# A change to a kernel

A Trainium2 kernel in raw Bass. Each change is traced through the code before it is run; then its result is given, and at the end why.

## The inputs

From the reference program:

~~~python
D_MODEL = 1024
BATCH = 1
SEQ = 256
DEPTH = 2
N_MIXERS = 2
N_A_LAYERS = (DEPTH + 1) // 2
N_B_LAYERS = DEPTH // 2
EPS = 1e-6
HG_HEADS = 6
HG_KDIM = 128
HG_VDIM = 128
HG_CHUNK = 64
HG_F = HG_HEADS * HG_KDIM
HG_V = HG_HEADS * HG_VDIM
MLA_HEADS = 6
MLA_Q_LORA = 384
MLA_KV_LORA = 256
MLA_NOPE = 128
MLA_ROPE = 64
MLA_QK = MLA_NOPE + MLA_ROPE
MLA_VDIM = 128
ROPE_THETA = 10000.0
Q_BLOCK = 128
MEM_LEN = 256
MEM_HEADS = 4
MEM_HDIM = 64
MEM_W = MEM_HEADS * MEM_HDIM
MIX_W = 768
OUT_W = MIX_W + MEM_W
HG_IN_W = 2 * HG_F + 2 * HG_V + MEM_W
MLA_IN_W = MLA_Q_LORA + MLA_KV_LORA + MLA_ROPE + MEM_W
D_FF = 2816
CONV_W = 3
DEPTH_2 = 1
CHUNK = 64
D_PLE = 256
D_CONV = 512
CONV_WIDTH = 31
N_HEADS_GLA = 4
D_GLA_K = 256
D_GLA_V = 512
HEAD_K = D_GLA_K // N_HEADS_GLA
HEAD_V = D_GLA_V // N_HEADS_GLA
GATE_RANK = 16
GATE_TAU = 16.0
D_MIX = D_CONV + D_GLA_V
D_IN = 2 * D_CONV + 2 * D_GLA_K + 2 * D_GLA_V + GATE_RANK
_drawn_inputs = setup_inputs
def setup_inputs(seed=0):
    out = dict(first_inputs(seed))
    for name, value in second_inputs(seed + 1).items():
        if name != "x":
            out[name + "_2"] = value
    return out
def setup_inputs(seed=0):
    import zlib
    import numpy as np
    out = dict(_drawn_inputs(seed))
    spreads = {}
    factors = {'mix_norm_g': 3.113,
     'mem_norm_g': 8.0,
     'mem_q_norm_g': 8.0,
     'mem_k_norm_g': 8.0,
     'conv_b': 2.706,
     'hg_out_norm_g': 4.366,
     'mla_qa_norm_g': 8.0,
     'mla_kva_norm_g': 8.0,
     'mla_q_norm_g': 8.0,
     'mla_k_norm_g': 8.0,
     'ffn1_norm_2': 3.646,
     'conv_b_2': 17.719,
     'conv_ln_g_2': 128.215,
     'conv_ln_b_2': 200.0,
     'gate_b_2': 5.132,
     'gla_norm_2': 31.392,
     'ffn2_norm_2': 27.147,
     'ple_norm_2': 200.0,
     'ffn_norm_g': 3.608,
     'mix_norm_2': 3.178,
     'gate_w_up_2': 2.836,
     'p_2': 4.297,
     'ple_w_gate_2': 6.14,
     'ple_w_proj_2': 4.305}
    for name, (base, spread) in spreads.items():
        noise = np.random.default_rng([zlib.crc32(name.encode()), seed]).standard_normal(out[name].shape)
        drawn = base * np.exp(spread * noise) if base else spread * noise
        out[name] = __import__('jax').numpy.asarray(drawn.astype(out[name].dtype))
    for name, factor in factors.items():
        out[name] = (out[name] * factor).astype(out[name].dtype)
    return out
~~~

## The kernel

This version passes the check below. Parts that the changes do not touch are left out, as marked.

~~~python
from contextlib import ExitStack
import numpy as np
import concourse.bass as bass
from concourse import mybir
F32 = mybir.dt.float32
F32R = mybir.dt.float32r
BF16 = mybir.dt.bfloat16
I32 = mybir.dt.int32
U8 = mybir.dt.uint8
ALU = mybir.AluOpType
ACT = mybir.ActivationFunctionType
AX = mybir.AxisListType.X
P = 128
S = 256
T = S // P
D = 1024
KT = D // P
EPS = 1e-6
UNIT = 3072
PIECE = UNIT // 3
NC3 = UNIT // KT
SLOTS = 3
D_FF = 2816
CH = D_FF // P
FFN_UNITS = CH + 1
HEADS = 6
HW = HEADS * P
MEM_HEADS, MEM_HD, MEM_W = 4, 64, 256
# ... lines 29 to 35 left out
U_F = 0
U_MEM0 = 2
U_Q = 4
U_I = 6
U_MEM1 = 8
U_G = 10
U_OUT0 = 12
U_FFN0 = U_OUT0 + 3
U_MLA = U_FFN0 + FFN_UNITS
U_UQ = U_MLA + 3
U_UKV = U_UQ + 2
U_OUT1 = U_UKV + 1
# ... lines 48 to 50 left out
U_OUT2 = U_IN2 + 7
U_FFN3 = U_OUT2 + 3
U_PROJ = U_FFN3 + FFN_UNITS
U_GATE = U_PROJ + 1
UNITS = U_GATE + 3
SWAPPED = {U_OUT2: U_OUT2 + 2, U_OUT2 + 2: U_OUT2, U_UQ + 1: U_UKV, U_UKV: U_UQ + 1}
R_UKV, R_UQ1 = U_UQ + 1, U_UKV
# ... lines 58 to 74 left out
def extent(u, p):
    if u in (U_FFN0, U_FFN1, U_FFN2, U_FFN3):
        used = 2 * PIECE
# ... lines 78 to 84 stand in the diff
    def __init__(self, sem):
        self.sem, self.n, self.turn, self.per = sem, 0, None, 0
    def inc(self, ins):
        ins.then_inc(self.sem, 1)
        self.n += 1
        return self.n
# ... lines 91 to 97 left out
def build(nc, stream, vectors, masks, x_in, mem_in, pos_in, ple_in, fin_in, out):
    with ExitStack() as ctx:
        def sb(name, shape, dt=F32):
            return ctx.enter_context(nc.sbuf_tensor(name, shape, dt))
        sems = {}
        def sem(name):
            if name not in sems:
                sems[name] = ctx.enter_context(nc.semaphore(name))
            return sems[name]
        raw = sb("raw", [P, SLOTS, UNIT])
        w_hi = sb("w_hi", [P, SLOTS, UNIT], F32R)
        w_lo = sb("w_lo", [P, SLOTS, UNIT], F32R)
        x = sb("x", [P, T, D])
        h_both = sb("h_both", [P, KT, 2, S], F32R)
        h_hi, h_lo = h_both[:, :, 0, :], h_both[:, :, 1, :]
        y_hi = sb("y_hi", [P, KT, S], F32R)
        y_lo = sb("y_lo", [P, KT, S], F32R)
        mem_k = sb("mem_k", [P, 2, 2, S])
        mem_v = sb("mem_v", [P, 2, T, MEM_W])
# ... lines 117 to 122 stand in the diff
        arena = sb("arena", [P, 9984])
        ps = ctx.enter_context(nc.psum_tensor("ps", [P, 8, 512], F32))
# ... lines 125 to 132 left out
        def A(at, *shape):
            return room(arena, at, shape)
# ... lines 135 to 138 left out
        ident, causal, tri, ones = V("ident", 0, P), V("causal", 0, P), V("tri", 0, P), V("ones", 0, P)
        xn, junk = A(0, T, D), A(2048, T, D)
        sq_out, rb = A(7168, 4, 512), A(5632, S)
        NORM = small[:, 200:202]
# ... lines 143 to 145 left out
        mk_tok = [mem_k[:, l, :, :] for l in range(2)]
        msk_f = A(256, NM)
        tr = [A(960 + 64 * i, T, HALF) for i in range(4)]
        hq, hk = A(0, HEADS, S), A(1536, HEADS, S)
        hD, hR = A(3072, HEADS, S), A(4608, HEADS, S)
        hE = A(6144, HEADS, S)
        hA = A(7680, HEADS * T, P)
        hO = A(9216, HEADS, P)
        hv, qm0 = room(xflat, 0, (T, HW)), room(xflat, 1536, (T, MEM_W))
        ho, hsq, hg = A(3072, T, HW), A(4608, T * HEADS, P), A(0, T, HW)
# ... lines 156 to 196 left out
        rings = [sem(f"raw_loaded{i}") for i in range(SLOTS)]
        s_hi, s_lo, s_used = sem("hi_ready"), sem("lo_ready"), sem("unit_used")
        s_evac, s_chain = sem("unit_evacuated"), sem("dve_chain")
# ... lines 200 to 232 left out
        GATE_ENDS = ((0, 0, 512, 5), (0, 512, 1024, 6), (1, 0, 512, 7), (1, 512, 768, 0), (1, 768, 1024, 1))
        GLA_UNITS = ((6, 7), (4, 5, 3), (0, 1, 2))
        GLA_ORDER = [k for ks in GLA_UNITS for k in ks]
        GT_BANK, K7_BANK = (6, 4), (4, 6)
# ... lines 237 to 247 stand in the diff
            return v.rearrange("p h (b z m) -> p (h b) z m", z=2, m=m)[:, :, 1, :]
        def left(v, m):
# ... lines 250 to 252 left out
        def _(sp):
            i0 = _cols["ident"][0]
            for t in range(T):
                sp.dma_start(x[:, t, :], x_in[:, t, :]).then_inc(sem(f"x_loaded{t}"), 16)
                if t == 0:
                    sp.dma_start(ident, vectors[:, i0:i0 + P]).then_inc(sem("ident_loaded"), 16)
# ... lines 259 to 262 left out
            for a, b in ((KT, i0), (i0 + P, NV)):
                sp.dma_start(vec[:, a:b], vectors[:, a:b]).then_inc(sem("vec_loaded"), 16)
# ... lines 265 to 269 left out
            def turns(a, b):
                with sp.Fori(0, b - a) as i:
                    for s in range(SLOTS):
                        u = a * SLOTS + SLOTS + s
                        sp.wait_ge(s_lo, i * 9 + (3 * (u - SLOTS) + 3))
                        sp.dma_start(raw[:, s, :], stream[bass.ds(i * SLOTS + u, 1)].rearrange("a p n -> p (a n)"))\
                            .then_inc(rings[s], 16)
            def one(u):
                sp.wait_ge(s_lo, (u - SLOTS) * 3 + 3)
                sp.dma_start(raw[:, u % SLOTS, :], stream[SWAPPED.get(u, u)]).then_inc(rings[u % SLOTS], 16)
# ... lines 280 to 285 left out
            turns(at - 1, UNITS // SLOTS - 1)
            for u in range(UNITS // SLOTS * SLOTS, UNITS):
# ... lines 288 to 290 left out
                sp.dma_start(out[t * P:(t + 1) * P, half * 512:half * 512 + 512],
                             xn[:, t, half * 512:half * 512 + 512]).then_inc(sem("out_stored"), 16)
# ... lines 293 to 308 stand in the diff
        @block.tensor
        def _(pe):
            def pieces(u, end):
                return u * 3 + -(-end // PIECE)
            def three(o, lh, ll, rh, rl, start, stop):
                pe.matmul(o, lh, rh, start=start, stop=False, skip_group_check=True)
                pe.matmul(o, lh, rl, start=False, stop=False, skip_group_check=True)
                return pe.matmul(o, ll, rh, start=False, stop=stop, skip_group_check=True)
            def full(o, l, r, start=True, stop=True):
                return pe.matmul(o, l, r, start=start, stop=stop, skip_group_check=True)
            def rows(u, c0, n, banks, ah, al, kts=KT, width=NC3, col=0, norm=None, part=None):
                s = u % SLOTS
                for k in range(*(part or (0, kts))):
                    r = slice(k * width + c0, k * width + c0 + n)
                    if k == 0 or pieces(u, r.stop) > pieces(u, r.stop - width):
                        pe.wait_ge(s_lo, pieces(u, r.stop))
                    if norm is not None and k == 2:
                        turn_rest(norm)
                    if norm is not None:
                        pe.wait_ge(sem("hT_ready"), KT * norm + k + 1)
                    for t in range(T):
# ... lines 330 to 335 stand in the diff
                for k in range(KT):
                    r = slice(k * NC3 + j * P, k * NC3 + j * P + P)
                    if k == 0 or pieces(u, r.stop) > pieces(u, r.stop - NC3):
                        pe.wait_ge(s_lo, pieces(u, r.stop))
                    if norm is not None:
                        pe.wait_ge(sem("hT_ready"), KT * norm + k + 1)
                    m = three(o, w_hi[:, s, r], w_lo[:, s, r], h_hi[:, k, :], h_lo[:, k, :], k == 0, k == KT - 1)
                return m
# ... lines 344 to 354 left out
            def kt_major(u, ah, al, ready, banks=(0, 1, 2, 3), norm=None, units=((0, 1, 2), (3, 4, 5), (6, 7)),
                         midway=None):
                def part(k, e, s, n, start, last):
                    t, half = LAST[n]
                    tt, r = slice(t * P, (t + 1) * P), slice(e + half * 512, e + half * 512 + 512)
                    return three(ps[:, banks[2 * t + half], :], ah[:, k, tt], al[:, k, tt],
                                 w_hi[:, s, r], w_lo[:, s, r], start, last)
                for at, ks in enumerate(units):
                    s, whole = (u + at) % SLOTS, ks if at < 2 else ks[:-2]
                    for k in whole:
                        e = (k - min(ks)) * D
                        pe.wait_ge(s_lo, pieces(u + at, e + D))
# ... lines 367 to 371 left out
                    if at < 2:
                        m.then_inc(s_used, 1)
                a, b = ks[-2:]
                for half in range(2):
                    for k in (a, b):
                        e = (k - min(ks)) * D
                        if half == 0:
                            pe.wait_ge(s_lo, pieces(u + 2, e + D))
                            ready(k)
                        for n in (2 * half, 2 * half + 1):
                            m = part(k, e, s, n, False, k == b)
                            if k == b:
                                m.then_inc(s_used if n == 3 else sem("sum_ready"), 1)
# ... lines 385 to 395 left out
            def turn(i, n):
# ... lines 397 to 402 left out
                for k in range(4 * half, 4 * half + 4):
                    m = pe.transpose(xt(i, k)[:, t * P:(t + 1) * P], x[:, t, k * P:(k + 1) * P], ident)
                    if t and k % 2:
                        m.then_inc(sem("xT_ready"), 1)
# ... lines 407 to 413 stand in the diff
                def lo_at(r, j, p):
                    return 3 * (U0 + j) + p + 1 if r is None else r * 9 + (3 * (U0 + j) + p + 1)
                def up_part(j, z, k):
                    s, a = (U0 + j) % SLOTS, slice(z * PIECE + k * P, z * PIECE + k * P + P)
                    return three(ps[:, 4 + j % 3, z * S:(z + 1) * S], w_hi[:, s, a], w_lo[:, s, a],
                                 h_hi[:, k, :], h_lo[:, k, :], k == 0, k == KT - 1)
# ... lines 420 to 426 left out
                def up(r, j):
# ... lines 428 to 430 left out
                    for z in range(2):
                        pe.wait_ge(s_lo, lo_at(r, j, z))
# ... lines 433 to 444 left out
                def first_up():
                    pe.wait_ge(s_lo, lo_at(None, 0, 1))
# ... lines 447 to 456 left out
                def down(r, j):
                    s, g = (U0 + j + 1) % SLOTS, j % 3
                    pe.wait_ge(s_lo, lo_at(r, j + 1, 2))
                    pe.wait_ge(sem("g_lo_done"), n0 + j + 1 if r is None else r * 3 + (n0 + j + 1))
                    for n, (t, half) in enumerate(LAST):
                        tt = slice(t * P, (t + 1) * P)
# ... lines 463 to 465 left out
                    m.then_inc(s_used, 1)
                def last_downs():
                    for half in range(2):
                        for j in (CH - 2, CH - 1):
# ... lines 470 to 473 left out
                            for t in range(T):
                                if half == 0 and j == CH - 1:
                                    pe.wait_ge(sem(("last_lo_done", "g_lo_done")[t]), (i + 1, n0 + CH)[t])
                                tt = slice(t * P, (t + 1) * P)
# ... lines 478 to 562 left out
            def beside_memory(k):
# ... lines 564 to 567 left out
                    ma_transposes(0)
                if k == 5:
# ... lines 570 to 587 stand in the diff
                        pe.wait_ge(sem("hT_ready"), k + 1)
                        for j in range(3):
                            r = slice(k * NC3 + j * P, k * NC3 + j * P + P)
# ... lines 591 to 598 stand in the diff
                        for t in range(T):
                            if k == 0:
                                pe.wait_ge(sem("mem_factors"), t + 1)
                            m = full(ps[:, 4 + k // 2, (k % 2) * S + t * P:(k % 2) * S + (t + 1) * P],
# ... lines 603 to 605 left out
                if u == U_Q:
                    mem_keys(0)
# ... lines 608 to 614 stand in the diff
                m_ = 1 << l
                for i in range(3):
# ... lines 617 to 629 left out
            pe.wait_ge(s_evac, EV[U_Q])
# ... lines 631 to 633 left out
            pe.wait_ge(s_evac, EV[U_Q + 1])
# ... lines 635 to 638 left out
            for l in range(LEVELS):
# ... lines 640 to 644 left out
                if l in (4, 5):
                    if l == 4:
                        pe.wait_ge(s_evac, EV[HG_UNITS[2]])
                    m = rows(U_G, 0, 384, (4, 5), h_hi, h_lo, part=(4 * (l - 4), 4 * (l - 3)))
                    if l == 5:
                        m.then_inc(s_used, 1)
                elif l == 6:
                    pe.wait_ge(s_evac, EV[HG_UNITS[3]])
# ... lines 653 to 657 left out
                if l >= 2:
                    pe.wait_ge(s_evac, EV[HG_UNITS[l - 2]])
# ... lines 660 to 662 left out
                    pe.wait_ge(sem("pred_done"), 5)
                if u in (U_I, U_I + 1):
# ... lines 665 to 674 stand in the diff
                for h in range(HEADS):
                    o = ps[:, 2 * t + h // 4, (h % 4) * P:(h % 4 + 1) * P]
                    hs = slice(h * P, (h + 1) * P)
                    if t:
                        full(o, hO[:, h, :], hv[:, 0, hs], True, False)
                    m = full(o, hA[:, h * T + t, :], hv[:, t, hs], t == 0, True)
# ... lines 681 to 683 left out
            for t in range(T):
                tt = slice(t * P, (t + 1) * P)
                for k in range(4, KT):
                    r = slice(k * NC3, k * NC3 + 384)
                    pe.wait_ge(s_lo, pieces(U_G + 1, r.stop))
                    m = three(ps[:, 6 + t, 0:384], h_hi[:, k, tt], h_lo[:, k, tt], w_hi[:, s, r], w_lo[:, s, r],
                              False, k == KT - 1)
                m.then_inc(s_used if t else sem("gate_half"), 1)
            pe.wait_ge(s_evac, EV[U_G])
            ma_queries(0)
            for h in range(HEADS):
                if h == 2:
                    pe.wait_ge(s_evac, EV[U_G + 1])
# ... lines 697 to 705 left out
            def c_transposes(i0, i1):
                for i in range(i0, i1):
                    src = cq[:, :, i * P:(i + 1) * P] if i < 3 else ckv[:, :, (i - 3) * P:(i - 2) * P]
                    b, col = ((6, 0), (6, S), (7, 0), (1, 0), (1, S))[i]
# ... lines 710 to 713 left out
            rows(U_MLA, 0, 384, (2, 4), h_hi, h_lo, norm=2).then_inc(s_used, 1)
            rows(U_MLA + 1, 0, 320, (3, 1), h_hi, h_lo).then_inc(s_used, 1)
            pe.wait_ge(s_evac, EV[U_MLA])
            c_transposes(0, 3)
            rows(U_MLA + 2, 0, MEM_W, (2, 0), h_hi, h_lo).then_inc(s_used, 1)
            pe.wait_ge(s_evac, EV[U_MLA + 1])
            c_transposes(3, 5)
            ckv_hi, ckv_lo = y_hi[:, 3:5, :], y_lo[:, 3:5, :]
            def head_T(h):
# ... lines 723 to 726 left out
                for b, nope, rot in ((2, q[:, :, h * QK:h * QK + P], q[:, :, h * QK + P:(h + 1) * QK]),
                                     (3, kv[:, :, h * 256:h * 256 + P], r)):
                    for n, (src, w) in enumerate(((nope, P), (rot, ROPE))):
                        for t in range(T):
                            m = pe.transpose(ps[0:w, b, n * S + t * P:n * S + (t + 1) * P], src[:, t, :], ident)
                m.then_inc(sem("qkT_ready"), 1)
            def head_S(h):
                r = qkT[h % 2]
# ... lines 735 to 742 stand in the diff
                        tt, ss = slice(t * P, t * P + P), slice(s_ * P, s_ * P + P)
                        m = full(bank[:, n * P:(n + 1) * P], r[0:w, a, tt], r[0:w, b, ss], False, part == 1)
# ... lines 745 to 754 left out
            def head_O(h):
# ... lines 756 to 761 left out
                full(ps[:, 6 + h % 2, P:S], kv[:, 1, vs], pT[:, 2, :], False, True).then_inc(sem("mla_o_ready"), 1)
# ... lines 763 to 765 left out
            rows(U_UQ, 0, 384, (4, 5), y_hi, y_lo, 3, 768).then_inc(sem("uq_ready"), 1)
            pe.wait_ge(sem("cT_done"), 3)
            keys_values(0, (7, 1)).then_inc(sem("ukv_ready"), 1)
            pe.wait_ge(s_evac, EV[U_MLA + 2])
            rows(U_UQ, 384, 384, (6, 0), y_hi, y_lo, 3, 768).then_inc(s_used, 1)
# ... lines 771 to 773 left out
            keys_values(2, (7, 1)).then_inc(s_used, 1)
            head_T(0)
            pe.wait_ge(s_evac, EV[U_UQ])
            pe.wait_ge(sem("k_sums"), 2)
            rows(R_UQ1, 0, 384, (6, 5), y_hi, y_lo, 3, 384).then_inc(s_used, 1)
# ... lines 779 to 781 left out
            pe.wait_ge(s_evac, EV[R_UKV])
# ... lines 783 to 785 left out
            pe.wait_ge(s_evac, EV[R_UQ1])
# ... lines 787 to 860 left out
            def pair_scores(bank, lhs, rhs):
                for par in range(2):
                    r = slice(par * 64, par * 64 + 64)
                    for f in range(2):
                        for t in range(T):
                            tt = slice(t * P, (t + 1) * P)
# ... lines 867 to 870 left out
            rows(U_IN2 + 5, 0, 384, (0, 2), h_hi, h_lo).then_inc(s_used, 1)
            conv(0, 3)
            pe.wait_ge(s_evac, EV[U_IN2 + 5])
# ... lines 874 to 888 left out
            rows(U_IN2 + 6, 0, 384, (0, 1), h_hi, h_lo, part=(2, KT)).then_inc(s_used, 1)
            conv(7, 13)
            pe.wait_ge(s_evac, EV[U_IN2 + 6])
# ... lines 892 to 902 left out
            def gla_y(k):
# ... lines 904 to 918 left out
                elif at == 2:
                    pe.wait_ge(sem("ysq_done"), 4)
                    for t in range(T):
                        for i in range(4):
                            m = full(ps[:, 7, S + t:S + t + 1], csq[:, i, t * P:(t + 1) * P], ones[:, 0:1], i == 0, i == 3)
                    m.then_inc(sem("var_ready"), 1)
# ... lines 925 to 931 stand in the diff
            ffn(3)
            s = U_PROJ % SLOTS
            for k in range(2):
                pe.wait_ge(s_lo, pieces(U_PROJ, (k + 1) * D))
                for n, (t, half) in enumerate(((0, 0), (0, 1), (1, 0), (1, 1))):
                    tt = slice(t * P, (t + 1) * P)
                    r = slice(k * D + half * 512, k * D + half * 512 + 512)
# ... lines 939 to 942 left out
            m.then_inc(s_used, 1)
            pe.wait_ge(sem("hT_ready"), KT * 7 + KT)
            def gate_part(k, n):
                t, a, b, bank = GATE_ENDS[n]
                s, e, tt = (U_GATE + k // 3) % SLOTS, (k % 3) * D, slice(t * P, (t + 1) * P)
# ... lines 948 to 950 left out
            for k in range(KT):
                pe.wait_ge(s_lo, pieces(U_GATE + k // 3, (k % 3) * D + D))
# ... lines 953 to 956 left out
            for n in range(2, 5):
                if n == 4:
                    pe.wait_ge(s_evac, EV[U_PROJ])
# ... lines 960 to 963 left out
        def _(act):
            evac = Count(s_evac)
            def copy(o, i, scale=1.0):
                return act.activation(o, i, ACT.Copy, scale=scale)
            def hi(r, u, p, up_done=False):
# ... lines 969 to 976 left out
                if u >= SLOTS and (p == 2 or (p == 0 and not up_done)):
                    act.wait_ge(s_used, u - 2 if r is None else r * 3 + (u - 2))
                a = extent(u, p) if r is None else slice(p * PIECE, (p + 1) * PIECE)
                copy(w_hi[:, s, a], raw[:, s, a]).then_inc(s_hi, 1)
            def split(u):
                for p in range(3):
                    hi(None, u, p)
            def unit(u, *moves):
                split(u + 2)
                evac_only(u, *moves)
            def evac_only(u, *moves):
                act.wait_ge(s_used, u + 1)
                for move in moves[:-1]:
                    move()
                evac.inc(moves[-1]())
# ... lines 992 to 1031 left out
            def ffn(i):
# ... lines 1033 to 1035 left out
                def body(r, j):
# ... lines 1037 to 1078 left out
                    copy(y_hi[:, g, :], gg[:, g, :]).then_inc(sem("g_hi_done"), 1)
# ... lines 1080 to 1091 left out
            def mem_kT(l):
                act.wait_ge(sem("mkT_ready"), l + 1)
                copy(mem_k[:, l, :, :].rearrange("p a b -> p (a b)"), ps[:, 4 + l, :], V("mk", l)).then_inc(sem("mkT_done"), 1)
# ... lines 1095 to 1097 left out
            def mem_attention(l):
# ... lines 1099 to 1113 left out
                copy(y_hi[:, 6:8, :].rearrange("p a b -> p (a b)"), ps[:, 4, :]).then_inc(sem("ma_y_hi"), 1)
# ... lines 1115 to 1122 left out
            act.activation(memn[:, 0:4, :].rearrange("p a b -> p (a b)"), mem[:, 0, :], ACT.Square,
                           scale=D ** -0.5, accum_out=small[:, 6:7]).then_inc(sem("mss_done"), 1)
            split(U_F + 1)
            def forget(n):
                h = 3 * n
                unit(U_F + n,
                     lambda: act.activation(hk[:, h:h + 2, :].rearrange("p a b -> p (a b)"), ps[:, 2 * n, :], ACT.Sigmoid),
                     lambda: act.activation(hk[:, h + 2, :], ps[:, 2 * n + 1, 0:S], ACT.Sigmoid))
# ... lines 1131 to 1134 left out
                m.then_inc(sem("memn_done"), 1)
            for k in range(KT):
# ... lines 1137 to 1148 stand in the diff
                act.wait_ge(sem("fg_done"), half + 1)
                v = hD[:, 3 * half:3 * half + 3, :].rearrange("p a b -> p (a b)")
                act.activation(v, v, ACT.Ln).then_inc(sem("ln_done"), 1)
            act.wait_ge(sem("masks_cast"), 1)
# ... lines 1153 to 1160 stand in the diff
            def exps(l):
                m = 1 << l
                for half in range(2):
                    hh = slice(3 * half, 3 * half + 3)
                    if l:
                        act.wait_ge(sem("upd_done"), 2 * (l - 1) + half + 1)
# ... lines 1167 to 1173 stand in the diff
                return [lambda t=t: copy(dst[:, t, a:a + n], ps[:, b + t, col:col + n]) for t in range(T)]
            def normed(dst, banks, n):
                return [lambda t=t: copy(dst[:, t, 0:n], ps[:, banks[t], 0:n], NORM[:, t:t + 1]) for t in range(T)]
            exps(0)
            queries(1)
            for l in range(LEVELS - 1):
                exps(l + 1)
                if l == 0:
                    split(U_Q + 3)
                if l >= len(HG_UNITS):
                    continue
                u = HG_UNITS[l]
                b = 4 if l % 2 == 0 else 6
# ... lines 1187 to 1195 stand in the diff
            def gate(n):
                for t in range(T):
                    if n and t == 0:
                        act.wait_ge(sem("gate_half"), 1)
                    else:
                        act.wait_ge(s_used, U_G + n + 1)
# ... lines 1202 to 1217 left out
            for h in range(HEADS):
                act.wait_ge(sem("yT_ready"), h // 2 + 1)
                copy(y_hi[:, h, :], ps[:, YT_BANK[h // 2], (h % 2) * S:(h % 2) * S + S], V("hgn")).then_inc(sem("y_hi_done"), 1)
# ... lines 1221 to 1235 left out
            def c_high(i0, i1):
                for i in range(i0, i1):
                    b, col = ((6, 0), (6, S), (7, 0), (1, 0), (1, S))[i]
                    act.wait_ge(sem("cT_ready"), (1, 1, 2, 3, 3)[i])
                    g = V("qa", i) if i < 3 else V("kva", i - 3)
                    copy(y_hi[:, i, :], ps[:, b, col:col + S], g).then_inc(sem("cT_hi_done"), 1)
# ... lines 1242 to 1375 left out
            def tap_diags(a, b):
                for n in range(a, b):
# ... lines 1378 to 1380 left out
                    copy(tapd[:, n % 7, :], ident, V("dw", i * TAPS + tap)).then_inc(sem("tap_ready"), 1)
# ... lines 1382 to 1389 left out
            act.activation(ec, ec, ACT.Exp, scale=1.0 / 16).then_inc(sem("gexp_done"), 1)
# ... lines 1391 to 1397 stand in the diff
                m = copy(gA[par][CHUNK:P, :, CHUNK:P], low[CHUNK:P, :, CHUNK:P])
# ... lines 1399 to 1428 left out
            for n, i in enumerate(GLA_ORDER[4:]):
                act.wait_ge(sem("yn_done"), n + 1)
                act.activation(csq[:, i, :], cy[:, i, :], ACT.Silu, scale=V("lng", i), bias=V("lnb", i)).then_inc(sem("cs_done"), 1)
                act.wait_ge(sem("cs_done"), n + 1)
                copy(y_hi[:, i, :], csq[:, i, :]).then_inc(sem("y_hi_done"), 1)
# ... lines 1434 to 1440 left out
            copy(y_hi[:, 3:5, :].rearrange("p a b -> p (a b)"), ps[:, 7, :]).then_inc(sem("ple_hi_done"), 1)
# ... lines 1442 to 1450 left out
            def end_sigmoid(n):
                t, a, b, bank = GATE_ENDS[n]
                act.wait_ge(sem("gate_sum"), n + 1)
                act.activation(sg[:, t, a:b], ps[:, bank, 0:b - a], ACT.Sigmoid,
                               scale=NORM[:, t:t + 1]).then_inc(sem("sg_done"), 1)
# ... lines 1456 to 1475 left out
        def _(dve):
# ... lines 1477 to 1488 left out
            def split(u):
                for p in range(3):
                    lo(None, u, p)
# ... lines 1492 to 1520 left out
                    dve.wait_ge(sem("ident_loaded"), 16)
# ... lines 1522 to 1561 left out
            def ffn(i):
# ... lines 1563 to 1565 left out
                def body(r, j):
# ... lines 1567 to 1581 left out
                    if cw:
                        marks = []
                        for tap in (1, 0):
                            for z in range(2):
                                col = _cols[cw][0] + 8 * j + 4 * z + tap
# ... lines 1587 to 1609 left out
                    if r is None and j == CH - 1:
                        for t in range(T):
                            tt = slice(t * P, (t + 1) * P)
# ... lines 1613 to 1625 left out
                    dve.tensor_tensor(y_lo[:, g, :], gg[:, g, :], y_hi[:, g, :], ALU.subtract).then_inc(sem("g_lo_done"), 1)
# ... lines 1627 to 1640 left out
            def head_sums(sq, groups, w):
                v = sq.rearrange("p t (h w) -> p (t h) w", w=w)
# ... lines 1643 to 1649 stand in the diff
                v = src.rearrange("p t (h w) -> p (t h) w", w=MEM_HD)
                dve.tensor_tensor(v, v, small[:, 72:80].unsqueeze(2).to_broadcast([P, 8, MEM_HD]), ALU.mult).then_inc(sem("mk_done"), 1)
            def ma_queries(l):
                qm = (qm0, qm1)[l]
# ... lines 1654 to 1657 left out
                dve.tensor_tensor(v, v, small[:, 72:80].unsqueeze(2).to_broadcast([P, 8, MEM_HD]), ALU.mult).then_inc(sem("ma_q_done"), 1)
# ... lines 1659 to 1695 left out
            dve.wait_ge(sem("vec_loaded"), 16 * 2)
# ... lines 1697 to 1700 left out
            dve.tensor_tensor(e.rearrange("p (l h) -> p l h", h=HEADS), lg,
                                  small[:, 162:168].unsqueeze(1).to_broadcast([P, 3, HEADS]), ALU.subtract).then_inc(sem("lb_max"), 1)
# ... lines 1703 to 1767 left out
            def update(l, half):
# ... lines 1769 to 1772 left out
                dve.tensor_tensor(rD, rD, lD[:, :, m - 1:m].to_broadcast([P, n, m]), ALU.add).then_inc(sem("upd_done"), 1)
# ... lines 1774 to 1780 left out
            dve.wait_ge(s_evac, EV[U_Q])
# ... lines 1782 to 1787 left out
            update(0, 1)
            dve.wait_ge(s_evac, EV[U_Q + 1])
# ... lines 1790 to 1796 stand in the diff
                for half in range(2):
                    n = 2 * l + half
                    bank = n % 4 if l else 6 + half
                    dve.wait_ge(sem("level_ready"), n + 1)
                    if l < LEVELS - 1:
                        dst = hA[:, 6 * half:6 * half + 6, :].rearrange("p a (b z m) -> p a b z m", z=2, m=m)[:, :, :, 1, :]
                        mk = msk[:, l * 64:(l + 1) * 64].rearrange("p (b m) -> p b m", m=m).unsqueeze(1)\
                            .to_broadcast([P, 6, 64 // m, m])
                        src = ps[:, bank, 0:384].rearrange("p (a b m) -> p a b m", a=6, m=m)
                        dve.copy_predicated(dst, mk, src).then_inc(sem("pred_done"), 1)
                    else:
                        dve.tensor_copy(hO[:, 3 * half:3 * half + 3, :].rearrange("p a b -> p (a b)"),
                                            ps[:, bank, 0:384]).then_inc(sem("pred_done"), 1)
# ... lines 1810 to 1833 left out
            for half in range(2):
                for t in range(T):
                    if half and t == 0:
                        dve.wait_ge(sem("gate_first"), 1)
                    else:
                        dve.wait_ge(s_evac, EV[U_G + half])
# ... lines 1840 to 1880 left out
            def c_low(i0, i1):
                for i in range(i0, i1):
                    b, col = ((6, 0), (6, S), (7, 0), (1, 0), (1, S))[i]
# ... lines 1884 to 1956 left out
            def head_S(h):
                dve.wait_ge(sem("mla_s_ready"), h + 1)
                c, f = 2 * (h % 2), q_factor(0, h) - h % 2
                bank = ps[:, h % 2, :].rearrange("p (a b) -> p a b", b=P)
# ... lines 1961 to 2197 left out
            squares(junk[:, 1, 768:1024], x[:, 1, 768:1024], small[:, 4:5], 1.0 / D).then_inc(sem("last_square"), 1)
# ... lines 2199 to 2202 left out
def lay_out(i):
    def grid(w, cols=None):
        k, n = w.shape
        g = w.reshape(k // P, P, n).transpose(1, 0, 2)
        return g if cols is None or cols == n else np.concatenate(
            [g, np.zeros((P, k // P, cols - n), w.dtype)], axis=2)
    def unit(*parts):
        flat = [p.reshape(P, -1) for p in parts]
        n = sum(p.shape[1] for p in flat)
        return np.concatenate(flat + [np.zeros((P, UNIT - n), np.float32)], axis=1)
    def model(w, a, b, w2=None, a2=0, b2=0):
        parts = [w[:, a:b]] + ([w2[:, a2:b2]] if w2 is not None else [])
        return unit(grid(np.concatenate(parts, axis=1), NC3))
# ... lines 2216 to 2218 left out
    def ffn(w_up, w_down):
        units = []
        for c in range(FFN_UNITS):
            parts = []
            for z in range(2):
                a = z * D_FF + c * P
                parts.append(grid(w_up[:, a:a + P]) if c < CH else np.zeros((P, PIECE), np.float32))
            parts.append(w_down[(c - 1) * P:c * P] if c else np.zeros((P, PIECE), np.float32))
            units.append(unit(*parts))
# ... lines 2228 to 2237 stand in the diff
    u += [unit(grid(uq[:, 0:768])), unit(grid(uq[:, 768:1152])), unit(grid(ukv))]
    u += kt_major(i["w_out"][1]) + ffn(i["w_up"][1], i["w_down"][1])
# ... lines 2240 to 2252 left out
    def col(g):
# ... lines 2254 to 2294 left out
    tok = lambda a: a.reshape(T, P, -1).transpose(1, 0, 2)
# ... lines 2296 to 2314 left out
~~~

## The check

Each version is built for the chip and then run in the instruction-level simulator with its race detector on. The run must end, and the outputs must be finite and agree with the reference within bounds. A version can fail by a data race, a semaphore race, a deadlock, NaN or inf, wrong values, a read of memory that it has not written, or a refusal by the build. The simulator fills memory that was never written with NaN and refuses most reads of bytes that still belong to an earlier tile.

## Change 1, to the kernel above

~~~diff
--- before.py
+++ after.py
@@ -78,7 +78,7 @@
     elif u in (U_FFN0 + CH, U_FFN1 + CH, U_FFN2 + CH, U_FFN3 + CH):
         used = UNIT if p == 2 else 0
     else:
-        used = {U_UQ: 3 * 768, R_UQ1: 3 * 384, U_OUT0 + 2: 2 * D, U_OUT1 + 2: 2 * D, U_OUT2: 2 * D,
+        used = {U_MEM0 + 1: PIECE, U_UQ: 3 * 768, R_UQ1: 3 * 384, U_OUT0 + 2: 2 * D, U_OUT1 + 2: 2 * D, U_OUT2: 2 * D,
                 U_PROJ: 2 * D, U_GATE + 2: 2 * D}.get(u, UNIT)
     return slice(p * PIECE, p * PIECE + min(max(used - p * PIECE, 2), PIECE))
 class Count:
@@ -117,6 +117,7 @@
         vec = sb("vec", [P, NV])
         msk = sb("msk", [P, NM], U8)
         zero = sb("zero", [P, P], BF16)
+        mask_b = sb("mask_b", [P, 2, P], BF16)
         trig = sb("trig", [P, 2, T, HALF])
         small = sb("small", [P, 208])
         mk_flat = sb("mk_sq", [P, T * MEM_W])
@@ -237,11 +238,12 @@
         LN = small[:, 144:146]
         YT_BANK = (4, 6, 7)
         HG_UNITS = [U_I, U_I + 1, U_MEM1, U_MEM1 + 1, U_G, U_G + 1]
+        Q_BANK, OWN_BANK = {1: 2, 4: 2, 5: 0}, (2, 3, 0)
         IN2_TILES = (U_IN2, U_IN2 + 1, U_IN2 + 3, U_IN2 + 4)
         TILE_BANKS = ((4, 2), (3, 1), (0, 2), (3, 1))
         SPREAD = (1, 3, 4, 5, 6)
         PE_TAPS = [(3, tap) for tap in range(TAPS)] + [(2, tap) for tap in range(SHARED)]
-        PLAIN = [0, 1, 2, 3, 4, 5] + HG_UNITS + [U_MLA, U_MLA + 1, U_MLA + 2, U_UQ, U_UQ + 1, U_UKV] + \
+        PLAIN = [0, 1, 3, 4, 5] + HG_UNITS + [U_MLA, U_MLA + 1, U_MLA + 2, U_UQ, U_UQ + 1, U_UKV] + \
                 [U_IN2, U_IN2 + 1, U_IN2 + 2, U_IN2 + 3, U_IN2 + 5, U_IN2 + 6, U_PROJ]
         EV = {u: i + 1 for i, u in enumerate(PLAIN)}
         def right(v, m):
@@ -293,16 +295,20 @@
             sp.wait_ge(sem("out_stored"), 16 * 2 * T)
         @block.gpsimd
         def _(pool):
-            pool.memset(zero[:, :], 0.0).then_inc(sem("zero_set"), 1)
+            pool.memset(zero[:, :], 0.0).then_inc(sem("pool_done"), 1)
             pool.wait_ge(sem("memT_lo_done"), 2)
-            pool.memset(A(4608, HEADS * S), 0.0).then_inc(sem("r_zero"), 1)
+            pool.memset(A(4608, HEADS * S), 0.0).then_inc(sem("pool_done"), 1)
+            pool.wait_ge(sem("ident_loaded"), 16)
+            pool.wait_ge(sem("vec_loaded"), 16 * 2)
+            pool.tensor_copy(mask_b[:, 0, :], ident)
+            pool.tensor_copy(mask_b[:, 1, :], causal).then_inc(sem("pool_done"), 1)
             pool.wait_ge(sem("hg_o_ready"), T + 1)
             pool.wait_ge(sem("ma_qT_ready"), 1)
             pool.dma_start(x[:, :, :], x_in).then_inc(sem("x_back"), 16)
             pool.wait_ge(sem("late_factors"), LATE.index(3) + 1)
             for par in range(2):
                 m = pool.memset(gA[par][CHUNK:P, :, 0:CHUNK], 0.0)
-            m.then_inc(sem("gA_clear"), 1)
+            m.then_inc(sem("pool_done"), 1)
             pool.wait_ge(sem("late_factors"), LATE.index(6) + 1)
             pool.dma_start(ple, ple_in).then_inc(sem("ple_loaded"), 16)
             pool.dma_start(fin, fin_in).then_inc(sem("fin_loaded"), 16)
@@ -330,6 +336,16 @@
                         tt = slice(t * P, (t + 1) * P)
                         m = three(ps[:, banks[t], col:col + n], ah[:, k, tt], al[:, k, tt],
                                   w_hi[:, s, r], w_lo[:, s, r], k == 0, k == kts - 1)
+                return m
+            def mem_rows(l, part, banks):
+                u = (U_MEM0, U_MEM1)[l] + part
+                for k in ((0, 1, 2, 3, 4, 5), (6, 7))[part]:
+                    a = (k - 6 * part) * 2 * MEM_W
+                    pe.wait_ge(s_lo, pieces(u, a + 2 * MEM_W))
+                    for t in range(T):
+                        tt, r = slice(t * P, (t + 1) * P), slice(a, a + 2 * MEM_W)
+                        m = three(ps[:, banks[t], :], y_hi[:, k, tt], y_lo[:, k, tt],
+                                  w_hi[:, u % SLOTS, r], w_lo[:, u % SLOTS, r], k == 0, k == KT - 1)
                 return m
             def cols(u, j, o, norm=None):
                 s = u % SLOTS
@@ -407,7 +423,7 @@
             def spread(i):
                 pe.wait_ge(sem("late_factors"), LATE.index(i) + 1)
                 for t in range(T):
-                    m = full(ps[:, 7, t * P:(t + 1) * P], NORM[:, t:t + 1].to_broadcast([P, P]), ident)
+                    m = pe.transpose(ps[:, 7, t * P:(t + 1) * P], NORM[:, t:t + 1].to_broadcast([P, P]), ident)
                 m.then_inc(sem("rb_ready"), 1)
             def ffn(i):
                 U0, n0 = FFNS[i][0], i * CH
@@ -570,18 +586,17 @@
                     ma_output(0)
                     mem_keys(1)
                 pe.wait_ge(sem("y_ready"), k + 1)
-            pe.wait_ge(sem("zero_set"), 1)
+            pe.wait_ge(sem("pool_done"), 1)
             warm(34)
             pe.wait_ge(sem("ident_loaded"), 16)
             norm(0)
             for n, u in enumerate((U_F, U_F + 1, U_MEM0, U_MEM0 + 1, U_Q, U_Q + 1)):
-                if n >= 2:
-                    pe.wait_ge(s_evac, EV[u - 2])
                 if u == U_MEM0:
+                    pe.wait_ge(s_evac, EV[U_F])
                     pe.wait_ge(sem("memT_lo_done"), 1)
-                    m = rows(u, 0, 384, (0, 1), y_hi, y_lo)
+                    m = mem_rows(0, 0, (0, 1))
                 elif u == U_MEM0 + 1:
-                    m = rows(u, 0, P, (2, 3), y_hi, y_lo)
+                    m = mem_rows(0, 1, (0, 1))
                 elif u == U_F:
                     for k in range(KT):
                         pe.wait_ge(s_lo, pieces(u, (k + 1) * NC3))
@@ -591,8 +606,10 @@
                             m = three(ps[:, j // 2, (j % 2) * S:(j % 2) * S + S], w_hi[:, 0, r], w_lo[:, 0, r],
                                       h_hi[:, k, :], h_lo[:, k, :], k == 0 and j % 2 == 0, k == KT - 1)
                 else:
+                    if n >= 2:
+                        pe.wait_ge(s_evac, EV[(U_F + 1, U_MEM0 + 1)[u - U_Q]])
                     for j in range(3):
-                        m = cols(u, j, ps[:, (n % 2) * 2 + j // 2, (j % 2) * S:(j % 2) * S + S])
+                        m = cols(u, j, ps[:, Q_BANK[n] + j // 2, (j % 2) * S:(j % 2) * S + S])
                 m.then_inc(s_used, 1)
                 if u == U_F:
                     for k in range(KT):
@@ -608,7 +625,7 @@
             def own(h):
                 for t in range(T):
                     n, tt = h * T + t, slice(t * P, (t + 1) * P)
-                    m = full(ps[:, n // 4, (n % 4) * P:(n % 4 + 1) * P], hk[:, h, tt], hq[:, h, tt])
+                    m = full(ps[:, OWN_BANK[n // 4], (n % 4) * P:(n % 4 + 1) * P], hk[:, h, tt], hq[:, h, tt])
                     if n % 4 == 3:
                         m.then_inc(sem("diag_ready"), 1)
             def level(l, half, bank):
@@ -665,10 +682,10 @@
                     m = rows(u, 0, 384, b, h_hi, h_lo)
                 elif u == U_MEM1:
                     pe.wait_ge(sem("memT_lo_done"), 2)
-                    m = rows(u, 0, 384, b, y_hi, y_lo)
+                    m = mem_rows(1, 0, (4, 5))
                 else:
-                    rows(u, 0, P, b, y_hi, y_lo)
-                    m = rows(u, P, MEM_W, b, h_hi, h_lo, col=P)
+                    mem_rows(1, 1, (4, 5))
+                    m = rows(u, PIECE, MEM_W, b, h_hi, h_lo, width=MEM_W)
                 m.then_inc(s_used, 1)
             for t in range(T):
                 pe.wait_ge(sem("pred_done"), 3 + 2 * (LEVELS - 1 + t))
@@ -735,8 +752,10 @@
                 if h >= 2:
                     pe.wait_ge(sem("mla_e_done"), h - 1)
                 bank = ps[:, h % 2, :]
-                full(bank[:, 0:2 * P].rearrange("p (a b) -> p a b", b=P), ident,
-                     causal.unsqueeze(1).to_broadcast([P, 2, P]), True, False)
+                if h == 0:
+                    pe.wait_ge(sem("pool_done"), 3)
+                full(bank[:, 0:2 * P].rearrange("p (a b) -> p a b", b=P), mask_b[:, 0, :],
+                     mask_b[:, 1, :].unsqueeze(1).to_broadcast([P, 2, P]), True, False)
                 pe.wait_ge(sem("qkT_done"), h + 1)
                 for part, (w, a, b) in enumerate(((P, 0, 2), (ROPE, 1, 3))):
                     for n, (t, s_) in enumerate(((0, 0), (1, 1), (1, 0))):
@@ -925,7 +944,7 @@
                 elif at == 3:
                     pe.wait_ge(sem("ln_factors"), 1)
                     for t in range(T):
-                        m = full(ps[:, 5, t * P:(t + 1) * P], LN[:, t:t + 1].to_broadcast([P, P]), ident)
+                        m = pe.transpose(ps[:, 5, t * P:(t + 1) * P], LN[:, t:t + 1].to_broadcast([P, P]), ident)
                     m.then_inc(sem("ln_ready"), 1)
                 pe.wait_ge(sem("y_ready"), KT * 2 + at + 1)
             kt_major(U_OUT2, y_hi, y_lo, gla_y, norm=6, units=GLA_UNITS)
@@ -1137,12 +1156,19 @@
                 act.wait_ge(sem("memn_done"), k // 2 + 1)
                 copy(y_hi[:, k, :], memn[:, k, :], V("mem0", k)).then_inc(sem("memT_hi_done"), 1)
             forget(1)
-            unit(U_MEM0, *[lambda t=t: copy(mk_tok[0][:, t, :], ps[:, t, 0:256]) for t in range(T)],
-                 *[lambda t=t: copy(mem_v[:, 0, t, 0:P], ps[:, t, 256:384]) for t in range(T)])
+            split(U_MEM0 + 2)
+            def memory(l, banks):
+                act.wait_ge(s_used, (U_MEM0, U_MEM1)[l] + 2)
+                for t in range(T):
+                    copy(mk_tok[l][:, t, :], ps[:, banks[t], 0:MEM_W])
+                for t in range(T):
+                    m = copy(mem_v[:, l, t, :], ps[:, banks[t], MEM_W:2 * MEM_W])
+                evac.inc(m)
             act.wait_ge(sem("ang_done"), 1)
             act.activation(trig[:, 0, :, :], tr[1], ACT.Sin).then_inc(sem("cos_done"), 1)
             act.activation(trig[:, 1, :, :], tr[0], ACT.Sin).then_inc(sem("sin_done"), 1)
-            unit(U_MEM0 + 1, *[lambda t=t: copy(mem_v[:, 0, t, P:256], ps[:, 2 + t, 0:P]) for t in range(T)])
+            split(U_MEM0 + 3)
+            memory(0, (0, 1))
             for k in range(KT):
                 copy(y_hi[:, k, :], memn[:, k, :], V("mem1", k)).then_inc(sem("memT_hi_done"), 1)
             for half in range(2):
@@ -1153,8 +1179,8 @@
             def queries(n):
                 h = 3 * n
                 evac_only(U_Q + n,
-                          lambda: act.activation(hq[:, h:h + 2, :].rearrange("p a b -> p (a b)"), ps[:, 2 * n, :], ACT.Silu),
-                          lambda: act.activation(hq[:, h + 2, :], ps[:, 2 * n + 1, 0:S], ACT.Silu))
+                          lambda: act.activation(hq[:, h:h + 2, :].rearrange("p a b -> p (a b)"), ps[:, 2 - 2 * n, :], ACT.Silu),
+                          lambda: act.activation(hq[:, h + 2, :], ps[:, 3 - 2 * n, 0:S], ACT.Silu))
             split(U_Q + 2)
             queries(0)
             mem_kT(0)
@@ -1167,7 +1193,7 @@
                         act.wait_ge(sem("level_ready"), 2 * (l - 1) + half + 1)
                     else:
                         act.wait_ge(sem("ln_done"), half + 1)
-                        act.wait_ge(sem("r_zero"), 1)
+                        act.wait_ge(sem("pool_done"), 2)
                     act.activation(right(hE[:, hh, :], m), right(hD[:, hh, :], m), ACT.Exp)
                     act.activation(left(hE[:, hh, :], m), left(hR[:, hh, :], m), ACT.Exp).then_inc(sem("exp_done"), 1)
             def tok(dst, b, n, a=0, col=0):
@@ -1187,9 +1213,11 @@
                 if u in (U_I, U_I + 1):
                     unit(u, *tok(hv, b, 384, (u - U_I) * 384))
                 elif u == U_MEM1:
-                    unit(u, *tok(mk_tok[1], b, 256), *tok(mem_v[:, 1], b, P, 0, 256))
+                    split(u + 2)
                 elif u == U_MEM1 + 1:
-                    unit(u, *tok(mem_v[:, 1], b, P, P), *tok(qm0, b, MEM_W, 0, P))
+                    split(u + 2)
+                    memory(1, (4, 5))
+                    evac_only(u, *tok(qm0, b, MEM_W))
                 else:
                     split(u + 2)
             act.wait_ge(sem("mult_done"), 2 * LEVELS)
@@ -1391,7 +1419,7 @@
             unit(U_IN2 + 5, *normed(gv, (0, 2), 384))
             tap_diags(7, 10)
             act.wait_ge(sem("g_s_ready"), 1)
-            act.wait_ge(sem("gA_clear"), 1)
+            act.wait_ge(sem("pool_done"), 4)
             for par in range(2):
                 low = ps[:, par, :].rearrange("p (a b) -> p a b", b=P)
                 copy(gA[par][0:CHUNK, :, :], low[0:CHUNK, :, :])
@@ -1643,7 +1671,7 @@
                 link(dve.tensor_reduce(small[:, 0:groups], v, AX, ALU.add))
             def mem_keys(l):
                 src = mk_tok[l]
-                dve.wait_ge(s_evac, EV[(U_MEM0, U_MEM1)[l]])
+                dve.wait_ge(s_evac, EV[(U_MEM0 + 1, U_MEM1)[l]])
                 link(dve.tensor_tensor(mk_sq, src, src, ALU.mult))
                 head_sums(mk_sq, 8, MEM_HD)
                 rsqrt(*stat(8), scale=1.0 / MEM_HD)
@@ -1790,7 +1818,7 @@
             times_queries(0, 1).then_inc(sem("mult_done"), 1)
             for b in range(3):
                 dve.wait_ge(sem("diag_ready"), b + 1)
-                dve.scalar_tensor_tensor(hA[:, 4 * b:4 * b + 4, :], ps[:, b, :].rearrange("p (a b) -> p a b", b=P),
+                dve.scalar_tensor_tensor(hA[:, 4 * b:4 * b + 4, :], ps[:, OWN_BANK[b], :].rearrange("p (a b) -> p a b", b=P),
                                              qs, ident.unsqueeze(1).to_broadcast([P, 4, P]), ALU.mult, ALU.mult).then_inc(sem("pred_done"), 1)
             def place(l):
                 m = 1 << l
@@ -2228,10 +2256,10 @@
         return units
     mk, hg, mla, w2 = i["w_mem_kv"], i["hg_w_in"][0], i["mla_w_in"][0], i["w_in_2"][0]
     uq, ukv = i["mla_w_uq"][0], i["mla_w_ukv"][0]
-    u = [model(hg, 768, 1152), model(hg, 1152, 1536), model(mk[0], 0, 384), model(mk[0], 384, 512)]
+    u = [model(hg, 768, 1152), model(hg, 1152, 1536), unit(grid(mk[0])[:, 0:6]), unit(grid(mk[0])[:, 6:8])]
     for a in (0, 1536):
         u += [model(hg, a, a + 384), model(hg, a + 384, a + 768)]
-    u += [model(mk[1], 0, 384), model(mk[1], 384, 512, hg, 3072, 3328)]
+    u += [unit(grid(mk[1])[:, 0:6]), unit(grid(mk[1])[:, 6:8], grid(hg[:, 3072:3328]))]
     u += [model(hg, 2304, 2688), model(hg, 2688, 3072)]
     u += kt_major(i["w_out"][0]) + ffn(i["w_up"][0], i["w_down"][0])
     u += [model(mla, 0, 384), model(mla, 384, 704), model(mla, 704, 960)]
~~~

### Trace

1. Hunks in order, no judgement.
- `extent`: `U_MEM0 + 1: PIECE`.
- New SBUF `mask_b` [P,2,P] BF16, 512 bytes per partition.
- `Q_BANK`, `OWN_BANK`; unit 2 leaves `PLAIN`, so `EV` shifts.
- Pool: `zero_set`, `r_zero` and `gA_clear` become `pool_done`; two `tensor_copy` into `mask_b`.
- PE: `mem_rows`; `spread` and the `LN` broadcast become transposes; first unit loop with new banks and waits; `own` banks; units 8 and 9; MLA mask operands.
- ACT: `memory`, `queries` banks, `pool_done` waits, units 8 and 9.
- DVE: `mem_keys` wait, diagonal banks.
- Host: layout of units 2, 3, 8, 9.

2. Layout. `unit(grid(mk[0])[:, 0:6])` gives 6*512 = 3072 columns. `[:, 6:8]` gives 1024, zero padded. Unit 9 is 1024 + 8*256 = 3072. `mem_rows` has a = (k - 6*part)*512: k=0 gives 0, k=5 gives 2560 to 3072, k=6 gives 0, k=7 gives 512 to 1024. These agree. The waits `pieces(u, a + 512)` are piece 1, 1, 2, 2, 3, 3 for part 0 and 1, 1 for part 1; no read straddles a piece. For unit 9's query part, `rows(u, PIECE, MEM_W, b, ..., width=MEM_W)` reads k*256+1024: k=0 stops at 1280 and waits piece 2, k=4 stops at 2304 and waits piece 3, k=7 stops at 3072.

3. Does the shortened extent leave unwritten weights? For unit 3, p=0 gives 1024 elements and p=1, 2 give `max(negative, 2)` = 2. `mem_rows(0, 1, ...)` reads only 0 to 1024. Unit 9 keeps the full `UNIT`. Closed.

4. Accumulation. Part 0 starts at k=0 on banks 0 and 1 (t=0, 1), each full 512 columns; part 1 continues with start False and stops at k=7. Between them PE issues nothing to banks 0 or 1: the next unit, U_Q, goes to `Q_BANK[4]` = 2. For l=1 the banks are 4, 5 in both parts. The printed query part uses `b`; ACT reads it with `b = 4 if l % 2 == 0 else 6`, so 6, 7 at l=3. PE's `b` is set in left-out lines; the line passing it for this unit existed before with the same ACT banks.

5. Bank reuse in the first loop. U_F uses 0, 1; U_F+1 uses 2, 3 (`Q_BANK[1]`). U_MEM0 on 0, 1 waits `EV[U_F]` = 1, the forget(0) evacuation. U_Q on 2, 3 waits `EV[U_F+1]` = 2. U_Q+1 on 0, 1 waits `EV[U_MEM0+1]` = 3, incremented after the last copy of `memory(0, (0, 1))`. `queries` reads `2 - 2*n` and `3 - 2*n`: 2, 3 then 0, 1. Matches.

6. `EV` against the increments. ACT increments in order: U_F 1, U_F+1 2, memory(0) 3, U_Q 4, U_Q+1 5, U_I 6, U_I+1 7, memory(1) 8, query part of unit 9 is 9, U_G 10. `PLAIN` gives U_MEM1 8 and U_MEM1+1 9. At l=4 PE waits `EV[HG_UNITS[2]]` = 8 before U_G writes banks 4, 5, exactly what memory(1) evacuates; at l=6 it waits 9 for banks 6, 7. At l=3 it waits `EV[HG_UNITS[1]]`, which frees 6, 7. At l=2 it waits `EV[U_I]`, which frees 4, 5.

7. Cycle between ACT and PE? ACT now does split(4) (s_used 2), trig, split(5) (s_used 3), memory(0) (s_used 4). PE units 2 and 3 wait on no later evacuation. At l=2 ACT only splits unit 10 (s_used 8). At l=3 it splits unit 11 (s_used 9), then waits s_used 10, as the old unit 9 evacuation did. PE reaches unit 9 without `EV[U_MEM1]`. No ACT-PE cycle.

8. DVE is the third party. `mem_keys(0)` now waits 3, which comes after ACT's `act.wait_ge(sem("ang_done"), 1)` and split(5). `mem_keys(1)` waits for memory(1), after exps(4). If DVE called `mem_keys(0)` before producing `ang_done` or the lo of unit 3, or `mem_keys(1)` before the level work that exps(4) needs, there would be a cycle. The call sites stand in left-out lines, so this stays open. PE consumes `mem_keys(0)` only after U_Q, and `mem_keys(1)` in `beside_memory`, long after the levels; neither printed use asks for an early call.

9. `own` banks. n = 2h + t: h=0, 1 bank 2; h=2, 3 bank 3; h=4, 5 bank 0. This is the old 0, 1, 2 under the permutation 0→2, 1→3, 2→0, the same one that moved U_Q from 0, 1 to 2, 3 and U_Q+1 from 2, 3 to 0, 1. So old waits on `EV[U_Q]` and `EV[U_Q + 1]` free the right banks. The DVE diagonal reads `OWN_BANK[b]`, as written.

10. Level banks were not permuted: `bank = n % 4 if l else 6 + half`. Level 1 now writes 2 and 3, holding diagonals b=0 and b=1; level 2 writes bank 0, holding b=2. Previously level 1's first half wrote bank 2, then holding b=2, so its left-out ordering had to follow DVE's third diagonal read. DVE reads b=0, 1, 2 in queue order, so that ordering covers b=0 and b=1 too; bank 0 comes later still. The exact wait is left out, but the old overwrite of b=2 needed it.

11. `pool_done`. Increments: zero 1, hR memset 2, second mask copy 3, second gA memset 4, all on Pool in program order. Waits are 1 (warm), 2 (exps), 3 (head_S), 4 (gA copy). Could a later increment stand in for an earlier one? The Trainium skill's GPSIMD page has each core start the next instruction as soon as it finishes its share of the one before, and counts an instruction complete only when all eight cores signal, so the fourth completion cannot precede the third. The page warns that successive Pool instructions do not synchronise cores; no Pool instruction here reads what another core wrote in the previous one, since both copies read DMA-loaded `vec`. Its added waits, `ident_loaded` 16 and `vec_loaded` 32, are the full counts of the printed loads. The value 3 does not depend on head_S or late_factors, so no cycle arises.

12. Mask matmul. Both operands are BF16 SBUF, output FP32 PSUM, start True. Identity 0/1 is exact in BF16; a causal mask's zeros are exact, and a large negative entry keeps its exponent. The entries are set in left-out code. h=0 waits 3 once; later heads follow it in PE order. The first mask copy lacks its own increment but finishes before the second.

13. Transposes. `pe.transpose(out, NORM[:, t:t+1].to_broadcast([P, P]), ident)` gives in.T @ identity, so out[m, n] = NORM[n], the same as the former product. Input and output are both FP32, meeting the PSUM page's rule that transposes write the input dtype. The two halves go to disjoint columns and nothing accumulates there. The step-0 operand was already a TensorE operand before.

14. y buffers and evacuation. y_hi for mem1 is rewritten after memory(0) waited s_used 4, so units 2 and 3 have finished reading. `mk_tok[l][:, t, :]` and `mem_v[:, l, t, :]` are 256 wide, matching 0:256 and 256:512 of each bank; K and V halves match the 512-wide weight.

15. Space: the growth is 512 bytes; NV is left out, so no total is formed.

16. Weighing. The riskiest printed access is level 1 and 2 writing banks that now hold diagonals 0, 1 and 2; DVE's in-order reads under the old ordering close it. The remaining risk is the unseen DVE position of `mem_keys` (deadlock). No printed line leads to a failure, so a pass is forecast.

Verdict before the run: it passes the check (chance of passing: 82 in 100).

### Result

The version passed the check.

## Why change 1 passed

A near version failed with a data race:

~~~text
PsumBankConflict: PSUM bank conflict (core 0): Activation READ(ps) and the earlier PE WRITE(ps) both use PSUM bank 0, partitions 0-31, and nothing orders them: the earlier instruction is PE instruction #350 and engine Activation is only synchronized with PE instructions through #330.
Prior Instruction I-648 :  PE Matmult out=[dt.float32@ps_set:[[4096, 128], [1, 256]]] in=[dt.float32r@h_both_set+2560:[[4096, 128], [1, 256]], dt.float32r@w_hi_set+8064:[[9216, 128], [1, 128]]] start_tensor_calc=False stop_tensor_calc=False tile_size=(128, 128) tile_position=(0, 0) 
[cut]
~~~

From that version to this one:

~~~diff
--- before.py
+++ after.py
@@ -1180,6 +1180,6 @@
                 h = 3 * n
                 evac_only(U_Q + n,
-                          lambda: act.activation(hq[:, h:h + 2, :].rearrange("p a b -> p (a b)"), ps[:, 2 * n, :], ACT.Silu),
-                          lambda: act.activation(hq[:, h + 2, :], ps[:, 2 * n + 1, 0:S], ACT.Silu))
+                          lambda: act.activation(hq[:, h:h + 2, :].rearrange("p a b -> p (a b)"), ps[:, 2 - 2 * n, :], ACT.Silu),
+                          lambda: act.activation(hq[:, h + 2, :], ps[:, 3 - 2 * n, 0:S], ACT.Silu))
             split(U_Q + 2)
             queries(0)
~~~

The place most easily broken is the bank permutation. `Q_BANK, OWN_BANK = {1: 2, 4: 2, 5: 0}, (2, 3, 0)` makes PE write `U_Q` into banks 2 and 3 and `U_Q + 1` into banks 0 and 1, so the ACT reader must follow. `queries` does: `ps[:, 2 - 2 * n, :]` and `ps[:, 3 - 2 * n, 0:S]` read 2, 3 for n=0 and 0, 1 for n=1, each behind `act.wait_ge(s_used, u + 1)` for its own unit.

The near version kept `ps[:, 2 * n, :]`. There `queries(0)` waits only for `U_Q`, yet reads bank 0, which PE is filling for `U_Q + 1`. The message fits: an Activation read of bank 0, an earlier PE matmul into it with `h_both_set` moving and `w_hi_set` stationary (the form `cols` issues), and ACT synchronized only through #330 while the writer is #350. The read itself is cut off, but the two versions differ only in `queries`, and of its old reads only that of `queries(0)` uses bank 0, so it is the reader. The deciding rule is the message's, that two engines on one bank need an order; the Trainium skill's PSUM page also requires it, per bank and quadrant.

Bank reuse holds too: `U_Q` waits for `EV[U_F + 1]` and `U_Q + 1` for `EV[U_MEM0 + 1]`, the increment ending `memory(0, (0, 1))`.

On a chip. No chip run of this version is shown, and a pass in the simulator leaves that open.

The trace in hindsight. The forecast was right. Step 5 decided it: it matched `queries` to `Q_BANK` and each write to its `EV` wait. One slip changes nothing: step 3 writes `max(negative, 2)` for p=1 as well as p=2, but at p=1 the argument is 1024 - 1024 = 0; the extent is 2 either way.

Step 8 left the DVE call sites of `mem_keys` open; the pass settles that they form no deadlock here. Step 10 leaned on an unprinted wait before level 1 and inferred it from the old bank 2 overwrite; the pass settles that order in the simulator. Step 4 took the query part's banks from a left-out line, and step 12 took the mask's BF16 exactness from left-out entries; the pass shows the result within bounds, not exactness.

To carry over. When a change permutes PSUM banks between units, list for each unit the bank its matmul writes and the bank its evacuation reads. A reader left on the old number meets the next unit's writes, if that unit now uses the bank, behind a wait that covers only its own unit.
